# A change to a kernel

A Trainium2 kernel in raw Bass. Each change is traced through the code before it is run; then its result is given, and at the end why.

## The inputs

From the reference program:

~~~python
D_MODEL = 1024
BATCH = 1
SEQ = 1024
DEPTH = 2
CHUNK = 64
N_MIXERS = 2
CONV_WIDTH = 4
EPS = 1e-6
D_RNN = D_MODEL
LRU_BLOCKS = 8
LRU_BLOCK_W = D_RNN // LRU_BLOCKS
RG_C = 8.0
GDN_HEAD_DIM = 128
GDN_HEADS = max(4, D_MODEL // GDN_HEAD_DIM)
GDN_DK = GDN_HEAD_DIM
GDN_DV = GDN_HEAD_DIM
GDN_HK = GDN_HEADS * GDN_DK
GDN_HV = GDN_HEADS * GDN_DV
GDN_PROJ = 2 * GDN_HK + 2 * GDN_HV + 2 * GDN_HEADS
DEPTH_2 = 1
CONV_WIDTH_2 = D_MODEL
CONV_SIZE = 31
SSM_WIDTH = D_MODEL // 2
SSM_GROUP = 16
SSM_GROUPS = SSM_WIDTH // SSM_GROUP
SSM_STATE = 64
DT_MIN = 0.001
DT_MAX = 0.1
RMS_EPS = 1e-6
LN_EPS = 1e-5
IN_SPLITS = (2 * CONV_WIDTH_2, CONV_WIDTH_2, SSM_WIDTH, SSM_WIDTH, D_MODEL, D_MODEL)
IN_WIDTH = sum(IN_SPLITS)
IN_OFFSETS = [int(v) for v in np.cumsum(IN_SPLITS)[:-1]]
_drawn_inputs = setup_inputs
def setup_inputs(seed=0):
    out = dict(first_inputs(seed))
    for name, value in second_inputs(seed + 1).items():
        if name != "x":
            out[name + "_2"] = value
    return out
def setup_inputs(seed=0):
    import zlib
    import numpy as np
    out = dict(_drawn_inputs(seed))
    spreads = {}
    factors = {'norm_g': 4.73,
     'lru_conv_b': 4.232,
     'lru_gate_b': 8.0,
     'gdn_a_log': 3.14,
     'gdn_onorm_g': 8.0,
     'conv_ln_bias_2': 4.792,
     'ssm_lambda_re_2': 8.0,
     'ssm_b_re_2': 3.293,
     'ssm_b_im_2': 3.282,
     'ssm_c_re_2': 3.234,
     'ssm_c_im_2': 3.263,
     'b_ssm_glu_2': 8.0}
    for name, (base, spread) in spreads.items():
        noise = np.random.default_rng([zlib.crc32(name.encode()), seed]).standard_normal(out[name].shape)
        drawn = base * np.exp(spread * noise) if base else spread * noise
        out[name] = jnp.asarray(drawn.astype(out[name].dtype))
    for name, factor in factors.items():
        out[name] = (out[name] * factor).astype(out[name].dtype)
    return out
~~~

## The kernel

This version passes the check below. Parts that the changes do not touch are left out, as marked.

~~~python
import math
from contextlib import ExitStack
import concourse.bass as bass
import numpy as np
from concourse import mybir
from concourse.alu_op_type import AluOpType as ALU
ACT = mybir.ActivationFunctionType
AX = mybir.AxisListType
F32 = mybir.dt.float32
P = 128
D = 1024
S = 1024
KT = D // P
TT = S // P
HALF = 512
HEADS = 8
CH = P
NCH = S // CH
# ... lines 19 to 30 left out
MASKED = -1.0e30
class Steps:
    def __init__(self, sem, names):
        self.sem, self.names = sem, names
        self.at = {n: k + 1 for k, n in enumerate(names)}
        assert len(self.at) == len(names)
        self.next = 0
    def ready(self, eng):
        eng.sem_inc(self.sem, len(self.names))
    def mark(self, ins, name):
        assert self.names[self.next] == name, (name, self.names[self.next])
        self.next = (self.next + 1) % len(self.names)
        ins.then_inc(self.sem, 1)
    def wait(self, eng, name, body=0, back=0):
        eng.wait_ge(self.sem, (body + 1 - back) * len(self.names) + self.at[name])
def block_program(nc, a, out):
    ctx = ExitStack()
    with ctx:
        def sem(name):
            return ctx.enter_context(nc.semaphore(name))
        def sb(name, shape, scope=ctx):
            return scope.enter_context(nc.sbuf_tensor(name, shape, F32))
        bank = ctx.enter_context(nc.psum_tensor("bank", [P, 8, HALF], F32))
        ident = sb("ident", [P, P])
        ones = sb("ones", [P, P])
# ... lines 56 to 59 left out
        vecs = sb("vecs", [P, 5, P])
# ... lines 61 to 90 left out
            def link(ins):
                count[0] += 1
                ins.then_inc(s, 1)
                eng.wait_ge(s, count[0])
# ... lines 95 to 97 left out
        rows = [
            [(["c"], a["c"][0]), (["norm_g0", "norm_g1"], a["norm_g"]), (["conv_b"], a["lru_conv_b"][0]),
             (["gate_b0", "gate_b1"], a["lru_gate_b"][0]), (["lam"], a["lru_lambda"][0]), (["ada_b0"], a["ada_b"][0, 0:2 * D]),
             (["ada_b1"], a["ada_b"][1, 0:2 * D]), ([f"lru_conv{j}" for j in range(TAPS4)], a["lru_conv_w"][0])],
            [(["conv_b2"], a["conv_b_2"][0]), (["ln_g"], a["conv_ln_gain_2"][0]), (["ln_b"], a["conv_ln_bias_2"][0]),
             (["glu_b"], a["b_ssm_glu_2"][0]), (["pre_g"], a["pre_norm_gain_2"][0]), (["onorm"], a["gdn_onorm_g"][0])],
# ... lines 104 to 136 left out
        w_ab = sb("w_ab", [P, KT, 2 * HEADS])
# ... lines 138 to 140 left out
        with ExitStack() as scope:
# ... lines 142 to 235 left out
            with nc.Block() as block:
# ... lines 237 to 327 left out
                def _(act):
# ... lines 329 to 424 left out
                    def low(t):
                        pe_a.wait(act, f"norm_flip{t}")
                        for k in range(KT // 2):
                            ins = act.activation(hT[:, k, bass.ts(t, P)], bank[:, 6, k * P:(k + 1) * P], ACT.Identity,
                                                 scale=cond[:, 1, KT + k:KT + k + 1], bias=cond[:, 1, k:k + 1])
# ... lines 430 to 446 left out
                def _(pe):
# ... lines 448 to 451 left out
                    def flip(t):
                        dve_a.wait(pe, f"normed{t}")
                        if t >= 3:
                            act_a.wait(pe, f"raw{t - 3}")
                        for k in range(KT):
                            last = nc.tensor.transpose(bank[:, 2 + 2 * (t % 3) + k // 4, (k % 4) * P:(k % 4 + 1) * P],
                                                       yT[:, t, k * P:(k + 1) * P], ident[:, :])
                        pe_a.mark(last, f"flip{t}")
# ... lines 460 to 628 left out
                def _(dve):
                    dve_a.ready(dve)
                    link = linker(dve, lam_chain)
                    def weigh(name, slot, src, ks):
                        w = weighted[:, slot, :]
                        for k in ks:
                            if k == 0:
                                ins = dve.tensor_scalar(w, src[:, k, :], c_act[:, k:k + 1], None, ALU.mult)
                            else:
                                dve_a.wait(dve, f"{name}_{k - 1}")
                                ins = dve.scalar_tensor_tensor(out=w, in0=src[:, k, :], scalar=c_act[:, k:k + 1], in1=w, op0=ALU.mult, op1=ALU.add)
# ... lines 640 to 687 left out
                    def finish(j):
# ... lines 689 to 691 left out
                        if q < 4:
                            ins = dve.tensor_tensor(cond[:, layer, 4 * q:4 * q + 4], bank[:, to, 0:4], vec(f"ada_b{layer}", 4 * q, 4), ALU.add)
                        else:
                            half = slice((q - 4) * HALF, (q - 3) * HALF)
                            ins = dve.tensor_tensor(gate_b[:, layer, half], gate_b[:, layer, half], bank[:, to, :], ALU.add)
                        dve_a.mark(ins, f"fin{j}")
                    dve.wait_ge(biases_loaded, 32)
                    def tap(n, j):
                        p = n % 2
                        acc = conv[:, p, :]
                        if j == 0:
# ... lines 703 to 707 left out
                            ins = dve.tensor_scalar(acc, padded[:, p, 0:S], vec("lru_conv0", n), vec("conv_b", n), ALU.mult, ALU.add)
                        else:
                            dve_a.wait(dve, f"c{n}_{j - 1}")
                            ins = dve.scalar_tensor_tensor(out=acc, in0=padded[:, p, j:j + S], scalar=vec(f"lru_conv{j}", n), in1=acc, op0=ALU.mult, op1=ALU.add)
# ... lines 712 to 740 left out
                    def part(name, n, out, to, which, product):
# ... lines 742 to 790 left out
                    def high(t):
                        pe_a.wait(dve, f"norm_flip{t}")
                        for k in range(KT // 2, KT):
                            ins = dve.tensor_scalar(hT[:, k, bass.ts(t, P)], bank[:, 7, (k - KT // 2) * P:(k - KT // 2 + 1) * P],
# ... lines 795 to 814 left out
        ST = GROUPS * GH // P
# ... lines 816 to 837 left out
        def load_state_rows(sp):
            for g in range(2):
                for x, n in enumerate(("ssm_c_re_2", "ssm_c_im_2")):
                    sp.dma_start(c_rows[:, x, :, g, :], a[n][0].rearrange("(t r) h p -> (r h) t p", t=ST)).then_inc(c_loaded, 16)
        with ExitStack() as scope:
            levels = [16, 32, 64]
            SB = levels[0]
            NB = P // SB
# ... lines 846 to 856 stand in the diff
            pool_a = Steps(sem("ab_pool"), ["fill", "masks"])
# ... lines 858 to 860 left out
            padded = sb("qkv_padded", [P, 3, PAD + S], scope)
            tok_shape = [P, NCH, P]
            cq, ck, cv = (sb(n, [P, S], scope) for n in ("cq", "ck", "cv"))
# ... lines 864 to 875 stand in the diff
            small = inv[0:NSYS, :, :].rearrange("p c d -> p (c d)")
            terms = invT[0:NSYS, :, :].rearrange("p c d -> p (c d)")
# ... lines 878 to 880 left out
            a_out, a_out_act, u_in, x_out, x_in, x_in_act, xT_in, xT_in_act = sem("gdn_a_out"), sem("gdn_a_out_act"), sem("gdn_u_in"), sem("gdn_x_out"), sem("gdn_x_in"), sem("gdn_x_in_act"), sem("gdn_xT_in"), sem("gdn_xT_in_act")
# ... lines 882 to 891 stand in the diff
            eps2 = sb("gdn_eps", [P, 2], scope)
            ab_rows = silu_z[:, :]
            AB_GROUPS = P // AB
            pj_pe = Steps(sem("gdn_proj_pe"), ["q", "k", "v", "z"])
            pj_act = Steps(sem("gdn_proj_act"), ["q_in", "k_in", "v_in", "z"])
            def halves(*names):
# ... lines 898 to 907 stand in the diff
                           + ["x_zero", "x_one", "x1"] + [f"{n}{r}" for r in range(2, SB // 2) for n in ("t", "x")]
# ... lines 909 to 915 stand in the diff
            q0 = quads[0]
            quads[0] += HEADS
            R4, R5 = pair(2).rearrange("p (c d) -> p c d", c=NCH), pair(3).rearrange("p (c d) -> p c d", c=NCH)
            def per_tok(name, h):
                return cols[name][:, h, :].unsqueeze(2).broadcast_to(tok_shape)
            def along(m):
                return m.unsqueeze(1).broadcast_to(tok_shape)
# ... lines 923 to 942 left out
            px_pe = Steps(sem("gdn_pair_pe"), ["P1a", "P2a", "P5a", "P6a", "P3a", "P7a", "P1b", "P2b", "P4a", "P6b", "P5b", "P7b", "P3b", "P4b"])
            px_act = Steps(sem("gdn_pair_act"), ["kept0a", "kept2a", "kept1a", "raw", "kept0b", "C21a", "kept1b", "kept2b", "zhi", "zlo"])
            px_dve = Steps(sem("gdn_pair_dve"), ["C11a", "C12a", "C22a", "C11b", "C22b", "C12b"])
            sums = {pr: Steps(sem(f"gdn_sums_{pr}"), ["S3", "S1", "S2", "S4"]) for pr in "ab"}
            tok_sums = Steps(sem("gdn_token_sums"), ["T1", "T3", "T2", "T4"])
# ... lines 948 to 959 left out
            with nc.Block() as block:
                @block.sync
                def _(sp):
# ... lines 963 to 984 left out
                    act_a.wait(sp, "g_rows")
                    sp.dma_start(g_dram, g_rows).then_inc(g_stored, 16)
# ... lines 987 to 1010 left out
                    pe_f.wait(sp, f"part{TT - 1}")
                    for b in range(3):
                        sp.dma_start(ring[:, b, :, :], columns(a["w_in_2"][0], US + b)).then_inc(w_loaded[b], 16)
                    pe_f.wait(sp, f"part{2 * TT - 1}")
# ... lines 1015 to 1017 left out
                def _(g):
# ... lines 1019 to 1022 left out
                    pool_a.ready(g)
                    link = linker(g, pool_chain)
                    def select(m, pattern, base, mult, fill, op=ALU.is_ge):
# ... lines 1026 to 1047 stand in the diff
                    sums["a"].ready(g)
                    sums["b"].ready(g)
                    def weight_sums(pr, head):
# ... lines 1051 to 1056 left out
                        done.mark(g.tensor_tensor(w["S2"], w["S1"], w["A11"], ALU.subtract), "S2")
                        done.wait(g, "S2", head - 1)
# ... lines 1059 to 1070 stand in the diff
                            weight_sums("a", h + 2)
                    weight_sums("a", 1)
# ... lines 1073 to 1077 left out
                def _(pe):
# ... lines 1079 to 1089 left out
                    def project_head(head, begun=False):
                        for b, name in enumerate(("q", "k", "v", "z")):
                            pe.wait_ge(w_loaded[b], (head + (q0 + 1)) * 16)
                            if b < 2:
                                pj_act.wait(pe, ("v_in", "z")[b], head, back=1)
# ... lines 1095 to 1177 left out
                    def each(dst, lhs, rhs, name):
                        for c in range(NCH):
                            last = nc.tensor.matmul(dst[:, c, :], lhs(c), rhs(c), start=True, stop=True)
                        hd_pe.mark(last, name)
# ... lines 1182 to 1187 left out
                    def flip(dst, src, name):
                        for c in range(NCH):
                            last = nc.tensor.transpose(dst[:, c, :], src(c), ident[:, :])
                        hd_pe.mark(last, name)
                    def body(h, after):
                        coming = project_pairs(h) if after is not None else partial_out()
                        def fill(n, in_last):
                            for _ in range(n if after is not None else in_last):
# ... lines 1196 to 1212 stand in the diff
                            fill(int(n > 0), 2)
                            if n == 0:
                                pe.wait_ge(x_in, (h + 1) * (16 * NB // 2))
                                pe.wait_ge(x_in_act, (h + 1) * (16 * NB // 2))
                                hd_act.wait(pe, "q_sq", h)
                            else:
                                for m, x in enumerate("ab"):
                                    hd_dve.wait(pe, f"invT{levels[n - 1]}{x}", h)
                                    if n == 1:
                                        hd_dve.wait(pe, "v_tok", h)
# ... lines 1223 to 1226 left out
                            if n < 2:
                                hd_pool.wait(pe, f"part{s}", h)
                            x_, xT_ = (inv, invT) if n else (base, baseT)
                            def settled(x):
                                if n:
                                    hd_act.wait(pe, f"inv{levels[n - 1]}{x}", h)
                            if n == 2:
                                each_half(R4[under, :, top], lambda c: AT[:, c, under], lambda c: inv[:, c, top], f"Y{s}", settled)
                                each_half(R4[top, :, under], lambda c: prod[:, c, top], lambda c: invT[:, c, under], f"YT{s}",
# ... lines 1236 to 1271 stand in the diff
                    first = project_head(0, begun=True)
                    for _ in range(KT):
                        next(first)
                    act_a.wait(pe, "rows")
                    pool_a.wait(pe, "masks")
# ... lines 1277 to 1294 left out
                    act_a.wait(pe, "exp_rest")
# ... lines 1296 to 1300 left out
                def _(act):
# ... lines 1302 to 1306 left out
                    def take(head, n, name):
                        pj_pe.wait(act, name, head)
                        (dve_k if name == "k" else hd_dve).wait(act, f"{name}c{TAPS4 - 1}", head, back=1)
                        pj_act.mark(act.activation(padded[:, n, PAD:], pair(n % 2), ACT.Copy), f"{name}_in")
                    def take_z(head):
                        pj_pe.wait(act, "z", head)
                        hd_dve.wait(act, "y", head, back=1)
                        pj_act.mark(act.activation(silu_z[:, :], pair(1), ACT.Silu), "z")
                    def key_silu(head):
# ... lines 1316 to 1322 stand in the diff
                        px_dve.wait(act, used + "ba"[pr == "b"], h, back=int(pr == "a"))
# ... lines 1324 to 1334 stand in the diff
                            act.dma_start(a_dram[:, b].rearrange("c m k -> m c k"), AT[rows_, :, rows_]).then_inc(a_out_act, 16)
# ... lines 1336 to 1338 left out
                        hd_act.mark(act.activation(cq[:, :], cq[:, :], ACT.Silu), "q_silu")
# ... lines 1340 to 1342 left out
                        hd_pe.wait(act, "q_flip", h)
# ... lines 1344 to 1355 left out
                        for s in levels:
                            if s == levels[0]:
                                hd_dve.wait(act, "q_ss", h)
                            for n, x in enumerate("ab"):
                                half = slice(n * NCH // 2, (n + 1) * NCH // 2)
                                hd_pe.wait(act, f"Y{s}{x}", h)
                                block_ = (under, half, top) if s == 64 else (slice(0, P), half, slice(0, P))
                                hd_act.mark(act.activation(prod[block_], R4[block_], ACT.Copy), f"prod{s}{x}")
                            if s == levels[1]:
                                hd_act.mark(act.activation(stat[:, 1, :], stat[:, 1, :], ACT.Sqrt, bias=eps2[:, 1:2], scale=float(P)), "q_rms")
                            if s < 64:
                                for n, x in enumerate("ab"):
                                    half = slice(n * NCH // 2, (n + 1) * NCH // 2)
                                    hd_pe.wait(act, f"F{s}{x}", h)
# ... lines 1370 to 1378 stand in the diff
                            if c:
                                output_square(h, c - 1)
                            if c == 1 and after is not None:
                                px_pe.wait(act, "P4a", h)
                                dve_k.wait(act, f"kc{TAPS4 - 1}", h)
                                px_act.mark(act.activation(padded[:, 1, PAD:PAD + HALF], bank[:, 0, :], ACT.Copy), "C21a")
# ... lines 1385 to 1389 left out
                        hd_act.wait(act, f"o_sq{NCH - 1}", h)
# ... lines 1391 to 1399 left out
                    ab = bank[:, 4, 0:P].rearrange("p (t x h) -> p x h t", x=2, h=HEADS)
                    act.wait_ge(row_loaded, 32)
                    act_a.mark(act.activation(neg_a[:, :], neg_a[:, :], ACT.Exp), "neg_a")
                    pe_a.wait(act, "rows")
                    act_a.mark(act.activation(ab_rows, pair(3), ACT.Copy), "rows")
                    pe_a.wait(act, "ab")
                    act_a.mark(act.activation(cols["beta"][:, :, :], ab[:, 1], ACT.Sigmoid), "beta")
                    dve_a.wait(act, "a_in")
# ... lines 1408 to 1426 left out
                def _(dve):
# ... lines 1428 to 1457 left out
                    ab = bank[:, 4, 0:P].rearrange("p (t x h) -> p x h t", x=2, h=HEADS)
# ... lines 1459 to 1490 left out
                    dve_a.mark(dve.tensor_scalar(cols["neg_exp_g"][:, :, :], cols["exp_g"][:, :, :], -1.0, None, ALU.mult), "neg")
                    act_a.wait(dve, "exp_rest")
# ... lines 1493 to 1503 left out
                    def add_parts(first, end):
                        for n in range(first, end):
                            c, t = GROUPS_OUT[n]
                            x_t = resid[:, t, c * HALF:(c + 1) * HALF]
                            pe_f.wait(dve, f"part{n}")
                            dve_f.mark(dve.tensor_tensor(x_t, x_t, bank[:, n % 4, :], ALU.add), f"sum{n}")
                    def body(h, after):
                        last_head = after is None
# ... lines 1512 to 1517 left out
                        hd_act.wait(dve, "k_sq", h)
# ... lines 1519 to 1524 left out
                        hd_dve.mark(dve.tensor_tensor(stat[:, 5, :], stat[:, 4, :], cols["beta"][:, h, :], ALU.mult), "a1")
                        hd_act.wait(dve, "decay", h)
                        hd_dve.wait(dve, "a1", h)
                        hd_dve.mark(dve.tensor_tensor(decay_a[:, :, :], decayT[:, :, :], stat[:, 5, :].unsqueeze(2).broadcast_to(tok_shape),
# ... lines 1529 to 1537 stand in the diff
                            fold("fold1", out_w1, gates[1].unsqueeze(1).broadcast_to([P, 7, HALF]), 2, 1)
                            fold("fold7", ring_flat[:, 6 * HALF:8 * HALF], gate_b[:, 1, :], 3, 1)
                            dve.wait_ge(x1_back, 32)
                            add_parts(0, 2)
                        dve.wait_ge(u_in, (h + 1) * 16)
                        HB, W = SB // 2, SB
# ... lines 1544 to 1572 left out
                        hd_pe.wait(dve, "qk", h)
# ... lines 1574 to 1576 left out
                        hd_act.wait(dve, "q_sq", h)
# ... lines 1578 to 1587 left out
                        hd_pe.wait(dve, "v_flip", h)
                        hd_act.wait(dve, "k_rms", h)
                        hd_dve.mark(dve.tensor_tensor(v_tok[:, :, :], R5, stat[:, 0, :].unsqueeze(2).broadcast_to(tok_shape), ALU.mult), "v_tok")
# ... lines 1591 to 1598 left out
                        for n, s in enumerate(levels):
                            def ready(dst, product):
                                def wait(x):
                                    hd_pe.wait(dve, f"{product}{s}{x}", h)
                                    if n:
                                        hd_dve.wait(dve, f"{dst}{levels[n - 1]}{x}", h)
                                        hd_pe.wait(dve, f"F{levels[n - 1]}{x}", h)
                                    else:
                                        dve.wait_ge(xT_in, (h + 1) * (16 * NB // 2))
                                        dve.wait_ge(xT_in_act, (h + 1) * (16 * NB // 2))
                                return wait
                            if n == 2:
                                for m, x in enumerate("ab"):
                                    half = slice(m * NCH // 2, (m + 1) * NCH // 2)
                                    ready("invT", "YT")(x)
                                    hd_dve.mark(dve.tensor_scalar(invT[top, half, under], R4[top, half, under], -1.0, None, ALU.mult), f"invT{s}{x}")
                            else:
                                half_step(invT, R4, invT if n else baseT, f"invT{s}", ready("invT", "YT"))
                            if n == 1:
                                hd_act.wait(dve, "q_rms", h)
# ... lines 1619 to 1644 stand in the diff
                        if after is not None:
                            tap(after, 1, 0, "k", ck)
                        by = inverse_root(h, 2, "o")
                        hd_dve.mark(dve.tensor_tensor(o_normed[:, :, :], o_tok, by, ALU.mult), "o_tok")
# ... lines 1649 to 1654 left out
                        px_act.wait(dve, "zlo", h, back=1)
                        hd_pe.wait(dve, "o_flip", h)
# ... lines 1657 to 1667 left out
        with ExitStack() as scope:
# ... lines 1669 to 1678 left out
            stat = sb("post_stat", [P, 2, TT], scope)
# ... lines 1680 to 1806 left out
            pe_b = Steps(sem("second_pe"), [x for t in range(11) for x in ([f"final{t}"] if t < TT else []) + ([f"flip{t - 3}"] if t >= 3 else [])
# ... lines 1808 to 1813 left out
            act_b = Steps(sem("second_act"), [x for t in range(11) for x in ([f"sq_x{t}"] if t < TT else []) + ([f"sq_xg{t - 1}", f"root{t - 1}"] if 1 <= t <= TT else []) + ([f"low{t - 3}"] if t >= 3 else [])]
# ... lines 1815 to 1829 left out
            dve_b = Steps(sem("second_dve"), [x for t in range(11) for x in ([f"x{t}"] if t < TT else []) + ([f"small_eps{t - 1}"] if 1 <= t <= TT else [])
# ... lines 1831 to 1838 left out
                          + ["gc0_C11", "inv", "scaled0", "scaled1", "gc0_C22", "gc0_C12", "scaled2", "y0"]
                          + [x for k in range(3, KT) for x in (f"scaled{k}", f"y{k - 2}")] + ["y6", "y7"] + join_names("gc1") + join_names("gc2") + join_names("gc3")
                          + [f"co_{x}_{m}" for m in range(KT // 2) for x in
                             (("C11", "C12", "gated", "merged", "C22", "gated_hi", "merged_hi") if m == 0 else
                              ("C11", "C22", "gated_hi", "merged_hi", "C12", "gated", "merged")) + ("gated_lo", "merged_lo")
# ... lines 1844 to 1850 stand in the diff
                    def load(name, w, n, kt=KT):
# ... lines 1852 to 1880 left out
                    for t in range(TT):
                        pool_b.wait(sp, f"xg{t}")
# ... lines 1883 to 1906 left out
                    sp.wait_ge(U4_summed["ab"], 16)
# ... lines 1908 to 1941 left out
                    for c, name in enumerate(("low", "high")):
                        dve_b.wait(sp, f"out_{name}_{LAST}")
                        sp.dma_start(out[0, (TT - 1) * P:, c * HALF:(c + 1) * HALF], result[:, TT - 1, c * HALF:(c + 1) * HALF]).then_inc(out_stored, 16)
                    sp.wait_ge(out_stored, 16 * (TT + 1))
# ... lines 1946 to 1951 stand in the diff
                    g.memset(st_re[:, :, 0:1], 0.0)
                    g.memset(st_im[:, :, 0:1], 0.0)
                    pool_b.mark(g.memset(K_lift[:, :, :], 0.0), "zero")
# ... lines 1955 to 1993 left out
                def _(pe):
# ... lines 1995 to 2214 left out
                    dve_b.wait(pe, "merge1")
                    single("ssm5")
# ... lines 2217 to 2222 stand in the diff
                    act_b.wait(pe, "gs2_sig21")
# ... lines 2224 to 2323 left out
                def _(act):
# ... lines 2325 to 2411 left out
                    def low(t):
                        pe_b.wait(act, f"flip{t}")
                        for k in range(KT // 2):
                            ins = act.activation(hT[:, k, t * P:(t + 1) * P], bank[:, 4 + 2 * (t % 2), k * P:(k + 1) * P], ACT.Copy, scale=vec("pre_g", k))
# ... lines 2416 to 2625 left out
                def _(dve):
                    dve_b.ready(dve)
                    link = linker(dve, chain)
                    TT_, TS, STT = dve.tensor_tensor, dve.tensor_scalar, dve.scalar_tensor_tensor
# ... lines 2630 to 2649 left out
                    def high(t):
                        pe_b.wait(dve, f"flip{t}")
                        for k in range(KT // 2, KT):
                            ins = TS(hT[:, k, t * P:(t + 1) * P], bank[:, 5 + 2 * (t % 2), (k - KT // 2) * P:(k - KT // 2 + 1) * P], vec("pre_g", k), None, ALU.mult)
# ... lines 2654 to 2678 left out
                    for g in range(2):
                        half = slice(g * NS, (g + 1) * NS)
                        ins = dve.tensor_copy(cc[half, :, :, :].rearrange("p x (t j) h -> p (x t) j h", t=ST),
# ... lines 2682 to 3104 left out
~~~

## The check

Each version is built for the chip and then run in the instruction-level simulator with its race detector on. The run must end, and the outputs must be finite and agree with the reference within bounds. A version can fail by a data race, a semaphore race, a deadlock, NaN or inf, wrong values, a read of memory that it has not written, or a refusal by the build. The simulator fills memory that was never written with NaN and refuses most reads of bytes that still belong to an earlier tile.

## Change 1, to the kernel above

~~~diff
--- before.py
+++ after.py
@@ -846,11 +846,10 @@
             cols = {n: sb(f"col_{n}", [P, HEADS, NCH], scope)
                     for n in ("g", "beta", "exp_g", "exp_rest", "exp_last", "neg_exp_g")}
             top, under = slice(0, P // 2), slice(P // 2, P)
-            level_mask = sb("level_mask", [P, len(levels) - 1, P], scope)
-            causal = sb("causal", [P, P], scope)
-            a_in = sb("a_in", [P, HEADS, NCH], scope)
-            step = sb("step", [P, HEADS, NCH], scope)
-            tmp = [sb(f"ab_tmp{n}", [P, HEADS, NCH], scope) for n in range(5)]
+            level_mask = [ones[:, :], vecs[:, 0, :]]
+            causal = w_ab[:, :, :].rearrange("p k j -> p (k j)")
+            scratch = sb("ab_scratch", [P, 7 * HEADS * NCH], scope)
+            a_in, step, *tmp = (scratch[:, n * HEADS * NCH:(n + 1) * HEADS * NCH].rearrange("p (h c) -> p h c", h=HEADS) for n in range(7))
             pe_a = Steps(sem("ab_pe"), ["rows", "ab", "cum", "g_flip", "last"])
             act_a = Steps(sem("ab_act"), ["neg_a", "rows", "beta", "abs", "exp", "g_rows", "exp_g", "exp_last", "exp_rest"])
             dve_a = Steps(sem("ab_dve"), ["fold", "a_in", "g_step", "g", "rest", "neg"])
@@ -864,12 +863,13 @@
             silu_z = sb("silu_z", [P, S], scope)
             k_tok, k_rest, v_tok, buf_a, buf_b, buf_c = (sb(n, tok_shape, scope) for n in ("k_tok", "k_rest", "v_tok", "buf_a", "buf_b", "buf_c"))
             prod, part0 = (sb(n, tok_shape, scope) for n in ("prod", "part0"))
-            decayT, attnT = (sb(n, tok_shape, scope) for n in ("decayT", "attnT"))
+            decayT, attnT, k_decayed = (sb(n, tok_shape, scope) for n in ("decayT", "attnT", "k_decayed"))
             base, baseT = (sb(n, tok_shape, scope) for n in ("base", "baseT"))
             tri, last_row = decayT[:, 0, :], decayT[:, 1, :]
             kT = ck[:, :].rearrange("p (c d) -> p c d", c=NCH)
             qT = cq[:, :].rearrange("p (c d) -> p c d", c=NCH)
             AT, inv, invT = buf_a, buf_b, buf_c
+            wT, u_tok = kT, v_tok
             part = [part0, k_tok]
             decay_a = k_tok
             NSYS = NCH * NB
@@ -882,10 +882,10 @@
             def view(of, at, *dims):
                 return bass.AP(of.tensor, of[:, at:at + 1].offset, [of.ap[0]] + [list(d) for d in dims])
             o_tok, o_normed = part0[:, :, :], AT
-            memory = sb("memory", [P, P], scope)
-            delta = sb("delta", [P, 2, P], scope)
-            g_rows = delta[0:HEADS * NCH, 0, :]
-            fold_ab = memory[:, 0:2 * HEADS]
+            memory = scratch[:, 0:P]
+            delta = scratch[:, P:3 * P].rearrange("p (b d) -> p b d", b=2)
+            g_rows = prod[0:HEADS * NCH, 0, :]
+            fold_ab = scratch[:, 3 * P:3 * P + 2 * HEADS]
             g_dram = nc.dram_tensor("g_scratch", (HEADS * NCH, P), F32, kind="Internal").ap()
             g_stored, g_in = sem("gdn_g_stored"), sem("gdn_g_in")
             stat = sb("gdn_stat", [P, 6, NCH], scope)
@@ -898,10 +898,11 @@
                 return [n + x for n in names for x in "ab"]
             hd_pe = Steps(sem("gdn_pe"), ["k_flip", "kk", "q_flip", "qk"]
                           + [n for s in levels for n in halves(f"Y{s}") + (["v_flip"] if s == levels[0] else []) + halves(f"YT{s}") + (halves(f"F{s}") if s < 64 else [])]
-                          + [f"{n}{c}" for c in range(NCH) for n in ("read", "new", "mem", "o")] + ["o_flip"])
-            hd_act = Steps(sem("gdn_act"), ["k_sq", "decay", "q_silu", "q_sq", "k_rms", "v_silu"]
+                          + ["Ua", "Wa", "Ub", "Wb"]
+                          + [f"{n}{c}" for c in range(NCH) for n in (("read",) if c else ()) + (("mem",) if c < NCH - 1 else ()) + ("o",)] + ["o_flip"])
+            hd_act = Steps(sem("gdn_act"), ["k_sq", "decay", "k_decayed", "q_silu", "q_sq", "k_rms", "v_silu"]
                            + [n for s in levels for n in halves(f"prod{s}") + (["q_rms"] if s == levels[1] else []) + (halves(f"inv{s}") if s < 64 else [])]
-                           + [n for c in range(NCH) for n in [f"new{c}", f"o{c}"] + ([f"o_sq{c - 1}"] if c else [])] + [f"o_sq{NCH - 1}", "o_rms"])
+                           + ["Wa", "Wb"] + [n for c in range(NCH) for n in [f"o{c}"] + ([f"o_sq{c - 1}"] if c else [])] + [f"o_sq{NCH - 1}", "o_rms"])
             dve_k, act_k = Steps(sem("gdn_keys_dve"), [f"kc{j}" for j in range(TAPS4)]), Steps(sem("gdn_keys_act"), ["k_silu"])
             hd_dve = Steps(sem("gdn_dve"), ["rel", "k_ss", "k_eps", "k_inv", "a1", "decay_a", "AT", "k_rest"]
                            + [f"qc{j}" for j in range(TAPS4)]
@@ -909,7 +910,7 @@
                            + ["low_t", "low", "corner_t", "corner", "xT"] + ["attn"]
                            + [f"vc{j}" for j in range(TAPS4)] + ["q_ss", "v_tok"]
                            + [n for s in levels for n in halves(f"invT{s}") + (["q_inv", "q_dec"] if s == levels[1] else [])]
-                           + ["mem_zero"] + [f"{n}{c}" for c in range(NCH) for n in ("delta", "mem", "o")]
+                           + ["Ua", "Ub"] + [f"{n}{c}" for c in range(NCH) for n in (("delta",) if c else ()) + (("mem",) if c < NCH - 1 else ()) + (("o",) if c else ())]
                            + ["o_inv", "o_tok", "y"])
             hd_pool = Steps(sem("gdn_pool"), ["rel"] + [f"part{s}" for s in levels[:-1]])
             gdn_zero = sem("gdn_zero")
@@ -1026,22 +1027,25 @@
                         link(g.affine_select(out=m, in_=m, compare_op=op, fill=fill, base=base, pattern=pattern,
                                              channel_multiplier=mult))
                     g.memset(tri, 1.0)
-                    g.memset(causal[:, :], 0.0)
                     g.memset(last_row, 1.0)
                     g.memset(base[:, :, :], 0.0)
                     g.memset(baseT[:, :, :], 0.0)
-                    pool_a.mark(g.memset(level_mask[:, :, :], 1.0), "fill")
+                    for m in level_mask:
+                        ins = g.memset(m, 1.0)
+                    pool_a.mark(ins, "fill")
                     pool_a.wait(g, "fill")
                     select(tri, [[1, P]], 0, -1, 0.0)
-                    select(causal[:, :], [[1, P]], 0, -1, MASKED)
                     select(last_row, [[0, P]], -(P - 1), 1, 0.0)
                     for n, s in enumerate(levels[:-1]):
                         nb = P // (2 * s)
-                        m = level_mask[:, n, :].rearrange("p (b r e) -> p b r e", r=2, e=s)
+                        m = level_mask[n].rearrange("p (b r e) -> p b r e", r=2, e=s)
                         select(m, [[0, nb], [1, 2], [0, s]], -1, 0, 0.0)
                         select(m, [[-2 * s, nb], [0, 2], [0, s]], 0, 1, 0.0)
                         select(m, [[2 * s, nb], [0, 2], [0, s]], s - 1, -1, 0.0)
-                    pool_a.mark(g.memset(a_in[:, :, :], 0.0), "masks")
+                    pool_a.mark(g.memset(a_in, 0.0), "masks")
+                    pe_a.wait(g, "rows")
+                    link(g.memset(causal, 0.0))
+                    select(causal, [[1, P]], 0, -1, MASKED)
                     add_U4(g, "ab")
                     add_U4(g, "zs")
                     act_a.wait(g, "exp_rest")
@@ -1059,12 +1063,12 @@
                         done.mark(g.tensor_tensor(w["S4"], w["A12"], w["S2"], ALU.subtract), "S4")
                     def body(h, second, first):
                         hd_dve.wait(g, "rel", h)
-                        hd_pool.mark(g.tensor_tensor(decayT[:, :, :], decayT[:, :, :], along(causal[:, :]), ALU.add), "rel")
+                        hd_pool.mark(g.tensor_tensor(decayT[:, :, :], decayT[:, :, :], along(causal), ALU.add), "rel")
                         hd_dve.wait(g, "xT", h)
                         for n, s in enumerate(levels[:-1]):
                             if n == 1:
                                 hd_dve.wait(g, f"vc{TAPS4 - 1}", h)
-                            hd_pool.mark(g.tensor_tensor(part[n % 2][:, :, :], AT[:, :, :], along(level_mask[:, n, :]), ALU.mult), f"part{s}")
+                            hd_pool.mark(g.tensor_tensor(part[n % 2][:, :, :], AT[:, :, :], along(level_mask[n]), ALU.mult), f"part{s}")
                         if second:
                             weight_sums("b", h + 1)
                         if first:
@@ -1196,17 +1200,17 @@
                                 next(coming, None)
                         fill(4, 0)
                         act_k.wait(pe, "k_silu", h)
+                        hd_dve.wait(pe, f"o{NCH - 1}", h, back=1)
+                        flip(R5, lambda c: kT[:, c, :], "k_flip")
+                        fill(2, 0)
                         hd_dve.wait(pe, "y", h, back=1)
-                        flip(R4, lambda c: kT[:, c, :], "k_flip")
-                        fill(2, 0)
-                        hd_dve.wait(pe, f"o{NCH - 1}", h, back=1)
-                        each(R5, lambda c: kT[:, c, :], lambda c: kT[:, c, :], "kk")
+                        each(R4, lambda c: kT[:, c, :], lambda c: kT[:, c, :], "kk")
                         fill(13, 18)
                         hd_act.wait(pe, "q_silu", h)
-                        hd_act.wait(pe, "k_sq", h)
+                        hd_dve.wait(pe, "AT", h)
+                        flip(R4, lambda c: qT[:, c, :], "q_flip")
+                        hd_act.wait(pe, "k_decayed", h)
                         hd_dve.wait(pe, "k_rest", h)
-                        flip(R4, lambda c: qT[:, c, :], "q_flip")
-                        hd_dve.wait(pe, "AT", h)
                         each(R5, lambda c: kT[:, c, :], lambda c: qT[:, c, :], "qk")
                         fill(11, 34)
                         for n, s in enumerate(levels):
@@ -1236,36 +1240,44 @@
                                           lambda x: hd_act.wait(pe, f"prod{s}{x}", h))
                                 continue
                             each_half(R4, lambda c: part[n % 2][:, c, :], lambda c: x_[:, c, :], f"Y{s}", settled)
+                            fill(int(n == 0), 4)
                             if n == 0:
                                 hd_act.wait(pe, "v_silu", h)
                                 hd_dve.wait(pe, "attn", h)
                                 flip(R5, lambda c: cv[:, c * P:(c + 1) * P], "v_flip")
                                 pe.wait_ge(xT_in, (h + 1) * (16 * NB // 2))
                                 pe.wait_ge(xT_in_act, (h + 1) * (16 * NB // 2))
-                            fill(int(n == 0), 4)
                             each_half(R4, lambda c: prod[:, c, :], lambda c: xT_[:, c, :], f"YT{s}",
                                       lambda x: hd_act.wait(pe, f"prod{s}{x}", h))
+                        fill(1, 0)
+                        for m, x in enumerate("ab"):
+                            half = range(m * NCH // 2, (m + 1) * NCH // 2)
+                            hd_dve.wait(pe, f"invT64{x}", h)
+                            for c in half:
+                                last = nc.tensor.matmul(R5[:, c, :], invT[:, c, :], v_tok[:, c, :], start=True, stop=True)
+                            hd_pe.mark(last, f"U{x}")
+                            for c in half:
+                                last = nc.tensor.matmul(R4[:, c, :], k_decayed[:, c, :], invT[:, c, :], start=True, stop=True)
+                            hd_pe.mark(last, f"W{x}")
                         for c in range(NCH):
+                            if c:
+                                hd_dve.wait(pe, f"mem{c - 1}", h)
+                                hd_pe.mark(nc.tensor.matmul(R4[:, 0, :], wT[:, c, :], memory[:, :], start=True, stop=True), f"read{c}")
+                                fill(1, 2)
+                                hd_dve.wait(pe, f"o{c - 1}" if c > 1 else "Ub", h)
+                                nc.tensor.matmul(R5[:, 4, :], qT[:, c, :], memory[:, :], start=True, stop=True)
+                                hd_dve.wait(pe, f"delta{c}", h)
+                            else:
+                                hd_dve.wait(pe, "Ua", h)
+                            new = delta[:, c % 2, :] if c else u_tok[:, 0, :]
+                            if c < NCH - 1:
+                                hd_pe.mark(nc.tensor.matmul(R5[:, 0, :], k_rest[:, c, :], new, start=True, stop=True), f"mem{c}")
                             if c == 0:
-                                fill(1, 0)
-                                hd_dve.wait(pe, "invT64b", h)
-                                hd_dve.wait(pe, "mem_zero", h)
-                                hd_dve.wait(pe, "v_tok", h)
-                            else:
-                                hd_dve.wait(pe, f"mem{c - 1}", h)
-                            hd_pe.mark(nc.tensor.matmul(R4[:, 0, :], kT[:, c, :], memory[:, :], start=True, stop=True), f"read{c}")
+                                fill(1, 4)
+                            hd_act.wait(pe, f"o{c - 1}" if c else "Wb", h)
+                            hd_pe.mark(nc.tensor.matmul(R4[:, 4, :], attnT[:, c, :], new, start=True, stop=True), f"o{c}")
                             if c:
-                                hd_dve.wait(pe, f"o{c - 1}", h)
-                                hd_act.wait(pe, f"o{c - 1}", h)
-                            nc.tensor.matmul(R5[:, 4, :], qT[:, c, :], memory[:, :], start=True, stop=True)
-                            fill(1, 2)
-                            hd_dve.wait(pe, f"delta{c}", h)
-                            hd_pe.mark(nc.tensor.matmul(R4[:, 4, :], invT[:, c, :], delta[:, 0, :], start=True, stop=True), f"new{c}")
-                            fill(1, 2)
-                            hd_act.wait(pe, f"new{c}", h)
-                            hd_dve.wait(pe, "k_rest", h)
-                            hd_pe.mark(nc.tensor.matmul(R5[:, 0, :], k_rest[:, c, :], delta[:, 1, :], start=True, stop=True), f"mem{c}")
-                            hd_pe.mark(nc.tensor.matmul(R4[:, 4, :], attnT[:, c, :], delta[:, 1, :], start=True, stop=True), f"o{c}")
+                                fill(1, 2)
                         fill(64, 2 * TT * KT)
                         hd_dve.wait(pe, "o_tok", h)
                         flip(R4, lambda c: o_normed[:, c, :], "o_flip")
@@ -1316,7 +1328,7 @@
                         dve_k.wait(act, f"kc{TAPS4 - 1}", head)
                         act_k.mark(act.activation(ck[:, :], ck[:, :], ACT.Silu), "k_silu")
                     def output_square(h, c):
-                        hd_dve.wait(act, f"o{c}", h)
+                        (hd_dve if c else hd_act).wait(act, f"o{c}", h)
                         hd_act.mark(act.activation(inv[:, c, :], o_tok[:, c, :], ACT.Square, accum_out=stat[:, 2, c:c + 1]), f"o_sq{c}")
                     def keep(n, pr, h, product, used):
                         px_pe.wait(act, product + pr, h)
@@ -1324,11 +1336,14 @@
                         px_act.mark(act.activation(kept[n], bank[:, 2 if n == 2 else SUM_BANK[pr], :], ACT.Copy), f"kept{n}{pr}")
                     def body(h, after):
                         hd_pe.wait(act, "k_flip", h)
-                        hd_act.mark(act.activation(inv[:, :, :], R4, ACT.Square), "k_sq")
+                        hd_act.mark(act.activation(inv[:, :, :], R5, ACT.Square), "k_sq")
                         if after is not None:
                             keep(0, "a", h, "P1", "C11")
                         hd_pool.wait(act, "rel", h)
                         hd_act.mark(act.activation(decayT[:, :, :], decayT[:, :, :], ACT.Exp), "decay")
+                        for c in range(NCH):
+                            ins = act.activation(k_decayed[:, c, :], R5[:, c, :], ACT.Copy, scale=cols["neg_exp_g"][:, h, c:c + 1])
+                        hd_act.mark(ins, "k_decayed")
                         hd_dve.wait(act, "AT", h)
                         for b in range(NB // 2, NB):
                             rows_ = slice(b * SB, (b + 1) * SB)
@@ -1370,9 +1385,11 @@
                                     hd_act.mark(act.activation(inv[:, half, :], R5[:, half, :], ACT.Copy), f"inv{s}{x}")
                             if s == levels[0] and after is not None:
                                 keep(0, "b", h, "P1", "C11")
+                        for n, x in enumerate("ab"):
+                            half = slice(n * NCH // 2, (n + 1) * NCH // 2)
+                            hd_pe.wait(act, f"W{x}", h)
+                            hd_act.mark(act.activation(wT[:, half, :], R4[:, half, :], ACT.Copy), f"W{x}")
                         for c in range(NCH):
-                            hd_pe.wait(act, f"new{c}", h)
-                            hd_act.mark(act.activation(delta[:, 1, :], R4[:, 4, :], ACT.Copy, scale=stat[:, 5, c:c + 1]), f"new{c}")
                             hd_dve.wait(act, "q_inv", h)
                             hd_pe.wait(act, f"o{c}", h)
                             hd_act.mark(act.activation(o_tok[:, c, :], R4[:, 4, :], ACT.Copy, scale=stat[:, 1, c:c + 1]), f"o{c}")
@@ -1529,9 +1546,9 @@
                                                       ALU.mult), "decay_a")
                         hd_pe.wait(dve, "kk", h)
                         hd_dve.wait(dve, "decay_a", h)
-                        hd_dve.mark(dve.tensor_tensor(AT[:, :, :], R5, decay_a[:, :, :], ALU.mult), "AT")
+                        hd_dve.mark(dve.tensor_tensor(AT[:, :, :], R4, decay_a[:, :, :], ALU.mult), "AT")
                         hd_pe.wait(dve, "k_flip", h)
-                        hd_dve.mark(dve.tensor_tensor(k_rest[:, :, :], R4, per_tok("exp_rest", h), ALU.mult), "k_rest")
+                        hd_dve.mark(dve.tensor_tensor(k_rest[:, :, :], R5, per_tok("exp_rest", h), ALU.mult), "k_rest")
                         for j in range(TAPS4):
                             tap(h, 0, j, "q", cq)
                         if last_head:
@@ -1619,26 +1636,36 @@
                                 hd_dve.mark(dve.reciprocal(stat[:, 1, :], stat[:, 1, :]), "q_inv")
                                 hd_dve.wait(dve, "q_inv", h)
                                 hd_dve.mark(dve.tensor_tensor(stat[:, 3, :], stat[:, 1, :], cols["exp_g"][:, h, :], ALU.mult), "q_dec")
-                            if last_head:
+                            if last_head and n < 2:
                                 add_parts(7 + n, 8 + n)
-                        hd_pe.wait(dve, f"o{NCH - 1}", h, back=1)
-                        hd_dve.mark(dve.memset(memory[:, :], 0.0), "mem_zero")
+                        for n, x in enumerate("ab"):
+                            half = slice(n * NCH // 2, (n + 1) * NCH // 2)
+                            hd_pe.wait(dve, f"U{x}", h)
+                            hd_dve.mark(dve.tensor_tensor(u_tok[:, half, :], R5[:, half, :],
+                                                          stat[:, 5, half].unsqueeze(2).broadcast_to([P, NCH // 2, P]), ALU.mult), f"U{x}")
                         for c in range(NCH):
-                            hd_pe.wait(dve, f"read{c}", h)
-                            hd_dve.mark(dve.scalar_tensor_tensor(out=delta[:, 0, :], in0=R4[:, 0, :],
-                                                                 scalar=cols["neg_exp_g"][:, h, c:c + 1],
-                                                                 in1=v_tok[:, c, :], op0=ALU.mult, op1=ALU.add), f"delta{c}")
+                            if c:
+                                hd_pe.wait(dve, f"read{c}", h)
+                                hd_dve.mark(dve.scalar_tensor_tensor(out=delta[:, c % 2, :], in0=R4[:, 0, :], scalar=stat[:, 5, c:c + 1],
+                                                                     in1=u_tok[:, c, :], op0=ALU.mult, op1=ALU.add), f"delta{c}")
+                            if c == 0:
+                                hd_pe.wait(dve, "mem0", h)
+                                hd_dve.mark(dve.tensor_copy(memory[:, :], R5[:, 0, :]), "mem0")
+                                if last_head:
+                                    add_parts(9, 10)
+                            elif c < NCH - 1:
+                                hd_pe.wait(dve, f"mem{c}", h)
+                                hd_dve.mark(dve.scalar_tensor_tensor(out=memory[:, :], in0=memory[:, :], scalar=cols["exp_last"][:, h, c:c + 1],
+                                                                     in1=R5[:, 0, :], op0=ALU.mult, op1=ALU.add), f"mem{c}")
                             if c == 1 and not last_head:
                                 join("C11b", padded[:, 2, PAD:PAD + HALF], 1, 0, "P2b", h)
                             if c == 6 and not last_head:
                                 px_act.wait(dve, "zhi", h, back=1)
                                 join("C22b", z_raw, 3, 2, "P7b", h)
-                            hd_pe.wait(dve, f"mem{c}", h)
-                            hd_dve.mark(dve.scalar_tensor_tensor(out=memory[:, :], in0=memory[:, :], scalar=cols["exp_last"][:, h, c:c + 1],
-                                                                 in1=R5[:, 0, :], op0=ALU.mult, op1=ALU.add), f"mem{c}")
-                            hd_act.wait(dve, f"o{c}", h)
-                            hd_dve.mark(dve.scalar_tensor_tensor(out=o_tok[:, c, :], in0=R5[:, 4, :], scalar=stat[:, 3, c:c + 1],
-                                                                 in1=o_tok[:, c, :], op0=ALU.mult, op1=ALU.add), f"o{c}")
+                            if c:
+                                hd_act.wait(dve, f"o{c}", h)
+                                hd_dve.mark(dve.scalar_tensor_tensor(out=o_tok[:, c, :], in0=R5[:, 4, :], scalar=stat[:, 3, c:c + 1],
+                                                                     in1=o_tok[:, c, :], op0=ALU.mult, op1=ALU.add), f"o{c}")
                             if last_head and c in (1, 2, 4, 6, 7):
                                 n = 10 + (1, 2, 4, 6, 7).index(c)
                                 add_parts(n, n + 1)
@@ -1844,7 +1871,7 @@
                              + (("tok_S3",) if m == 1 else ())]
                           + [f"{x}_{m}" for m in range(LAST) for x in ("C11", "C22", "half", "C12", "inv", "scaled", "out", "inv_odd", "scaled_low", "scaled_high", "out_odd")]
                           + [f"{x}_{LAST}" for x in ("x_scaled", "C11", "C12", "inv", "scaled", "C22", "out", "half", "gain_high", "gain_low", "inv_odd", "out_low", "out_high")])
-            pool_b = Steps(sem("second_pool"), ["zero"] + [f"xg{t}" for t in range(TT)])
+            pool_b = Steps(sem("second_pool"), ["ones", "zero"] + [f"xg{t}" for t in range(TT)])
             with nc.Block() as block:
                 @block.sync
                 def _(sp):
@@ -1946,6 +1973,7 @@
                 @block.gpsimd
                 def _(g):
                     pool_b.ready(g)
+                    pool_b.mark(g.memset(ones[:, :], 1.0), "ones")
                     g.memset(half_pi[:, :], math.pi / 2)
                     g.memset(ln_eps[:, :], LN_EPS)
                     g.memset(post_eps[:, :], EPS)
@@ -2217,6 +2245,7 @@
                     two_columns("gs3")
                     dve_b.wait(pe, f"total{KT - 1}")
                     dve_b.wait(pe, "merge5")
+                    pool_b.wait(pe, "ones")
                     for h in range(2):
                         last = nc.tensor.matmul(bank[:, 4 + h, :], ones[:, :], total[:, h * HALF:(h + 1) * HALF], start=True, stop=True)
                     pe_b.mark(last, "sums")
~~~

### Trace

1. Hunks in order.
- Allocations: `level_mask` becomes `ones` and `vecs[:, 0, :]`; `causal` becomes `w_ab`; `a_in`, `step`, `tmp` become slices of `scratch`.
- `k_decayed` is new; `wT` = `kT`, `u_tok` = `v_tok`; `memory`, `delta`, `fold_ab` lie in `scratch`; `g_rows` lies in `prod`.
- Step lists `hd_pe`, `hd_act`, `hd_dve`: `new` and `mem_zero` go; U, W, `k_decayed` come.
- Pool: mask setup; `causal` is built after PE `rows`.
- PE: `k_flip` to R5, `kk` to R4, new U/W products, new chunk loop.
- Act: `k_sq` reads R5, then `k_decayed`, W copies, no `new`. DVE: `AT` and `k_rest` swap banks, U scaling, new loop.
- Last scope: Pool refills `ones` and PE waits for it.

2. Space. Removed: 1024 + 512 + 7*256 + 512 + 1024 = 4864 bytes per partition. Added: 1792 + 4096 = 5888. Net +1024. The total cannot be formed from printed lines.

3. Do scratch slices collide? Each is 64 columns. `memory` covers `a_in` and `step`, `delta` covers tmp 0-3, and `fold_ab` is columns 384-399, in tmp 4. `a_in` is zeroed at 0-63, disjoint from the fold. The gate arithmetic is in left-out lines; `memory` is first written by DVE at `mem0`, long after PE waits for `exp_rest`. No printed line shows a clash.

4. Masks. `vecs` slot 0 holds 120 rows of first-part vectors (c, norm_g, conv_b, gate_b, lam, ada_b, lru_conv). The last scope's `pre_g` and the GDN `onorm` sit in the second row list. `ones` is refilled by `g.memset(ones[:, :], 1.0)`, marked first in `pool_b` as its list says, and the printed reader has `pool_b.wait(pe, "ones")`. `w_ab` has 8*16 = 128 columns, fits `causal`, and is overwritten only after `pe_a.wait(g, "rows")`. Could that deadlock? PE's later `pool_a.wait(pe, "masks")` is met before Pool's new wait, so no cycle. Both `causal` writes are linked, so Pool's read in `rel` is ordered.

5. `g_rows` in `prod`: the store reads it after `act_a.wait(sp, "g_rows")`. The first visible later writer is `prod16a`, which depends on `decayT` built from the stored g. The link through `g_in` is left out, but the dependency is by data.

6. Step order. PE after F32 and Y/YT64: Ua, Wa, Ub, Wb; c=0: mem0, o0; c=1: read1, mem1, o1; c=7: read7, o7. The list agrees. DVE: Ua, Ub, mem0; delta1, mem1, o1; delta7, o7. Agrees. Act: k_sq, decay, k_decayed, q_silu; later Wa, Wb, o0, o1, o_sq0. Agrees.

7. Head start. `k_flip` to R5 waits DVE `o7` back=1, the last reader of bank 7. `kk` to R4 waits `y` back=1, the reader of `o_flip`. `q_flip` to R4 waits `AT`, which read R4. `qk` to R5 waits `k_decayed` and `k_rest`; `k_sq` precedes `k_decayed` on Act. Every overwrite is covered.

8. Could Act and DVE read one bank together? Act's eight `k_decayed` copies read banks 6 and 7 after `decay`; DVE's `k_rest` reads them after `decay_a`, `kk`, `AT`, with no wait on `k_decayed`. The Trainium skill's PSUM page says two engines reading one bank and quadrant collide too. This pair is unordered. The earlier Act read, `k_sq`, is waited for by DVE. A race check on conflicting accesses (one a write) finds nothing here; whether the simulator counts two reads is not shown. It stays open.

9. `neg_exp_g` now has an Act reader. DVE marks `neg` before its `rel`; Pool waits DVE `rel`; Act waits Pool `rel`. VectorE is strict FIFO, so the write is complete.

10. Algebra. Old: new = stat5 * T(v - exp_g * K M). New: U = T v * stat5. W's product `k_decayed^T @ invT` is (T k_decayed)^T, so `read` = -T(exp_g K)M, and `delta` = stat5*read + U. Equal. For c=0 memory was zero, so `memory = R5`, new = `u_tok[:, 0]`, and o0 loses a zero term.

11. U/W hazards. Ua writes bank 6 after Y64 waited for both `inv32` copies; `v_tok` was awaited at n=1. Wa writes bank 4 after `invT64a` and `prod64a`. DVE overwrites `v_tok` half a after Ua, while Ub reads half b. Act overwrites `ck` after W; `kk`, `k_flip` and `qk` precede on PE. The next head's key tap into `ck` comes after DVE `delta7`, which waited for `read7`.

12. Chunk loop. c=0: mem0 to bank 6 after DVE Ua; o0 to bank 5 after Act Wb. c=1: read1 to bank 4, Act copies done; q product to bank 7 after Ub; o1 after Act o0. c=4: mem3 gates read4, o3 gates bank 7, and delta slot 0 was last read by o2, before read4. c=7: read7 after mem6, no mem7, o7 after Act o6. DVE's write of `memory` at mem{c} follows PE's mem{c}, issued after the q product. All closed.

13. Fills: could DVE starve? Let X be the last head's fills before the loop. `add_parts(9, 10)` formerly had X+2 fills before PE blocked on delta0; now X+4+2 before delta1. Part 10: X+10 both before and after (PE blocks at delta2). For other heads, `C11b` now sits after mem1: fills 1+1+2+1 = 5, against 1+2+2 = 5. `C22b`: 15 against 15. The early `fill(int(n == 0), 4)` before `v_flip` needs only sums of earlier parts and a fold, all of which DVE makes before it waits for `v_flip`; their lines are partly left out. No cycle appears.

14. o path. `output_square` for c=0 waits Act's own o0; `o_tok` chunk 0 is read by DVE after Act o7. `delta1` reading `u_tok` is ordered through mem0 and read1.

15. Weighing. No certain fault was found. The riskiest new access is the `ck` overwrite by W, closed by `hd_pe.wait(act, f"W{x}", h)` and by delta7's wait on read7. The residue is the paired read of R5 (step 8), the extra 1 KiB, and hidden uses of `ones` and slot 0. The forecast is a pass, with a data race as the likeliest alternative.

Verdict before the run: it passes the check (chance of passing: 77 in 100).

### Result

The version failed with a data race.

~~~text
PsumBankConflict: PSUM bank conflict (core 0): DVE READ(bank) and the earlier Activation READ(bank) both use PSUM bank 6, partitions 0-31, and nothing orders them: the earlier instruction is Activation instruction #187 and engine DVE is only synchronized with Activation instructions through #183.
Prior Instruction I-3407 : ACT Activation out=[dt.float32@k_decayed_set+384:[[1024, 128], [1, 128]]] in=[dt.float32@bank_set+3456:[[4096, 128], [1, 128]], 0, dt.float32@col_neg_exp_g_set:R[Activation_tmp_3405][[64, 128], [1, 1]], 0] func=ActivationFunctionType.Copy 
Current Instruction I-3908 : DVE TensorTensor out=[dt.float32@k_rest_set:[[1024, 128], [1, 1024]]] in=[dt.float32@bank_set+3072:[[4096, 128], [1, 1024]], dt.float32@col_exp_rest_set:R[DVE_tmp_3909][[64, 128], [1, 8], [0, 128]]] op=AluOpType.mult  update:S[gdn_dve]++1
~~~

## Trying a fix

Step 8 found this pair. Instruction #187 is the `k_decayed` copy of chunk 3: offset 3456 is 384 past bank 6's start at 3072, where DVE's `k_rest` reads. DVE's last Act wait is `decay`, #183. `k_rest` needs a wait for `k_decayed`.

~~~diff
--- before.py
+++ after.py
@@ -1549,4 +1549,5 @@
                         hd_dve.mark(dve.tensor_tensor(AT[:, :, :], R4, decay_a[:, :, :], ALU.mult), "AT")
                         hd_pe.wait(dve, "k_flip", h)
+                        hd_act.wait(dve, "k_decayed", h)
                         hd_dve.mark(dve.tensor_tensor(k_rest[:, :, :], R5, per_tok("exp_rest", h), ALU.mult), "k_rest")
                         for j in range(TAPS4):
~~~

The mark `k_decayed` sits on the last of Act's eight copies, so banks 6 and 7 are both free of Act before `k_rest` reads them. Those copies directly follow `decay`, which DVE already awaits, and need nothing later from DVE, so no cycle arises. No count or space changes. The printed U, W and chunk accesses have bank orderings. Values, or a left-out use of `ones` or `vecs` slot 0, remain the risk. Chance of passing: 85 in 100.

The patched version passed the check.

The run confirms that the added wait removes the reported conflict and that no other fault hid behind it in this check; it was not run on a chip. The patch cures the fault. It gives up the overlap of `k_rest` with the eight `k_decayed` copies, while `AT` may still run beside them. The kept `hd_pe.wait(dve, "k_flip", h)` adds nothing, and added nothing before the patch: DVE has already waited for `kk`, a later count of the same semaphore. No other printed place needs mending.

## Why change 1 failed

The deciding rule, in the message and in the Trainium skill's PSUM page, is that two engines on one bank and quadrant conflict even when both read.

In the earlier kernel `k_sq` and `k_rest` both read R4, but `k_sq` precedes `decay` on Activation, so the wait for `decay` that DVE makes before `decay_a` also covered it. The new reader comes after `decay`, outside that cover.

That page measured ScalarE-read with VectorE-read: `PSUM_COLLISION`, mostly wrong data. A chip would be harmed whenever the reads overlap in time; this kernel's timing there is not run.

The trace in hindsight. Step 8 named the pair and even cited the PSUM page's rule that two readers collide. Then it assumed "A race check on conflicting accesses (one a write) finds nothing here" and left the place open.

Nothing supported that assumption. The check as printed does not say that a race needs a write, and the cited page counts reads against reads. The step had already stated "This pair is unordered", which decides the case whatever the timing.

Step 13 has a smaller slip, which does not bear on the failure. It says that the old `add_parts(9, 10)` had X+2 fills before PE blocked on `delta0`. The old DVE code ran `add_parts(9, 10)` before it marked `mem_zero`, and PE waited for `mem_zero` before `read0` and before those two fills, so the count was X. The new count of X+6 holds, and the change still leaves more fills there than before.

Step 15 carried the error on: "No certain fault was found", with the pair demoted to residue behind the `ck` overwrite. The other residues named, the extra 1 KiB and hidden uses of `ones` and slot 0, stand unchanged in the patched version and did not fail there.

To carry over. When a change lets ScalarE and VectorE both access one PSUM bank in the same quadrant, even only to read, look for waits, direct or through another engine, that order the two accesses themselves; a shared wait on the matmul or transpose that filled the bank is not enough.
